# A change to a kernel

A Trainium2 kernel in Tile. Each change is traced through the code before it is run; then its result is given, and at the end why.

## The inputs

From the reference program:

~~~python
D_MODEL = 1024
BATCH = 1
SEQ = 256
DEPTH = 2
GRID_W = 64
CTX_LEN = 256
N_MIXERS = 2
N_A = (DEPTH + 1) // 2
N_B = DEPTH // 2
N_MOD = 9
D_FF = 2816
CONV_DIM = D_MODEL
CONV_W = 3
MLA_HEADS = 8
QK_NOPE = 128
QK_ROPE = 64
QK_HEAD = QK_NOPE + QK_ROPE
V_HEAD = 128
Q_LORA = 256
KV_LORA = 128
ROPE_BASE = 10000.0
QK_SCALE = QK_HEAD ** -0.5
Q_BLOCK = 128
EPS = 1e-6
kernel_name = "hybrid_shortconv_mla_macaron_dit"
_drawn_inputs = setup_inputs
def setup_inputs(seed: int = 0) -> dict:
    key = jax.random.key(seed)
    ks = jax.random.split(key, 24)
    f32 = jnp.float32
    def nrm(k, shape, scale):
        return jax.random.normal(k, shape, f32) * scale
    def gain(k, shape):
        return 1.0 + 0.1 * jax.random.normal(k, shape, f32)
    D = D_MODEL
    return {
        "x": nrm(ks[0], (BATCH, SEQ, D), 1.0),
        "c": nrm(ks[1], (BATCH, D), 1.0),
        "ctx": nrm(ks[2], (BATCH, CTX_LEN, D), 1.0),
        "c_ctx": nrm(ks[3], (D,), 1.0),
        "w_mod": nrm(ks[4], (DEPTH, D, N_MOD * D), 0.5 * D ** -0.5),
        "b_mod": nrm(ks[5], (DEPTH, N_MOD * D), 0.02),
        "g_norm": gain(ks[6], (DEPTH, 3, D)),
        "ffn_w1": nrm(ks[7], (DEPTH, 2, D, D_FF), D ** -0.5),
        "ffn_w3": nrm(ks[8], (DEPTH, 2, D, D_FF), D ** -0.5),
        "ffn_w2": nrm(ks[9], (DEPTH, 2, D_FF, D), D_FF ** -0.5),
        "sc_w_in": nrm(ks[10], (N_A, D, 3 * CONV_DIM), D ** -0.5),
        "sc_conv": nrm(ks[11], (N_A, CONV_W, CONV_DIM), CONV_W ** -0.5),
        "sc_w_out": nrm(ks[12], (N_A, CONV_DIM, D), CONV_DIM ** -0.5),
        "mla_w_a": nrm(ks[13], (N_B, D, Q_LORA + KV_LORA + QK_ROPE), D ** -0.5),
        "mla_g_qa": gain(ks[14], (N_B, Q_LORA)),
        "mla_w_uq": nrm(ks[15], (N_B, Q_LORA, MLA_HEADS * QK_HEAD), Q_LORA ** -0.5),
        "mla_g_kva": gain(ks[16], (N_B, KV_LORA)),
        "mla_w_ukv": nrm(ks[17], (N_B, KV_LORA, MLA_HEADS * (QK_NOPE + V_HEAD)), KV_LORA ** -0.5),
        "mla_g_q": gain(ks[18], (N_B, QK_HEAD)),
        "mla_g_k": gain(ks[19], (N_B, QK_HEAD)),
        "mla_w_o": nrm(ks[20], (N_B, MLA_HEADS * V_HEAD, D), (MLA_HEADS * V_HEAD) ** -0.5),
    }
def setup_inputs(seed=0):
    import zlib
    import numpy as np
    out = dict(_drawn_inputs(seed))
    spreads = {}
    factors = {'ctx': 3.897, 'mla_g_qa': 8.0, 'mla_g_kva': 8.0, 'mla_g_q': 8.0, 'mla_g_k': 8.0}
    for name, (base, spread) in spreads.items():
        noise = np.random.default_rng([zlib.crc32(name.encode()), seed]).standard_normal(out[name].shape)
        drawn = base * np.exp(spread * noise) if base else spread * noise
        out[name] = __import__('jax').numpy.asarray(drawn.astype(out[name].dtype))
    for name, factor in factors.items():
        out[name] = (out[name] * factor).astype(out[name].dtype)
    return out
~~~

## The kernel

This version passes the check below. Parts that the changes do not touch are left out, as marked.

~~~python
# ... lines 1 to 4 stand in the diff
from concourse import mybir
from concourse._compat import with_exitstack
F32 = mybir.dt.float32
F32R = mybir.dt.float32r
AF = mybir.ActivationFunctionType
ALU = mybir.AluOpType
AX = mybir.AxisListType
P = 128
D = 1024
ND = D // P
NLAT = 256
NCTX = 256
T = NLAT + NCTX
DEPTH = 2
NMOD = 9
DFF = 2816
NF = DFF // P
PARTS = ((0, 7), (7, 14), (14, 22))
GMAX = 8
HEADS = 8
QK_NOPE = 128
QK_ROPE = 64
QK_HEAD = QK_NOPE + QK_ROPE
V_HEAD = 128
Q_LORA = 256
# ... lines 30 to 36 stand in the diff
GRID_W = 64
ROPE_BASE = 10000.0
LAT = (0, NLAT)
CTX = (NLAT, T)
ALL = (0, T)
V_BMOD = 0
V_GN = V_BMOD + DEPTH * NMOD * ND
V_CONV = V_GN + DEPTH * 3 * ND
V_GQA = V_CONV + 3 * ND
V_GKVA = V_GQA + 2
V_GQN = V_GKVA + 1
V_GKN = V_GQN + 1
V_GQR = V_GKN + 1
V_GKR = V_GQR + 64
V_N = V_GKR + 64
NB = 3
RAWB = 2
MODB = 4
EARLY = ("gh", "gl", None, "gh")
NROW = 16
CP = 32
MOD_US = 8.0
WCOLS = 16 * P
NZ = NLAT + 2
ZCUT = 3
class Kern:
    def __init__(self, ctx, tc, a, out):
        self.ctx, self.tc, self.nc, self.a, self.out = ctx, tc, tc.nc, a, out
        pool = lambda name, bufs=1, **k: ctx.enter_context(tc.tile_pool(name=name, bufs=bufs, **k))
        self.const = pool("const")
        self.big = pool("big")
        self.wp = pool("wp", NB)
        self.rawp = pool("rawp", RAWB)
        self.tmp = pool("tmp", 2)
        self.psum = pool("psum", 8, space=bass.MemoryType.PSUM)
        self.n = 0
# ... lines 73 to 78 stand in the diff
        a = self.a
        u = []
        def ffn(l, s):
            for i, (f0, f1) in enumerate(PARTS):
                for f in range(f0, f1):
                    u.append((a["w13"][l, s, f], 16 * P))
                for d in range(ND // 2):
                    u.append((a[f"w2_{i}"][l, s, d], 2 * (f1 - f0) * P))
        ffn(0, 0)
        for ch in range(ND):
            u.append((a["cin_cu"][ch], 16 * P))
            u.append((a["cin_b"][ch], 8 * P))
        for i in range(ND // 2):
            u.append((a["cout"][i], 16 * P))
        ffn(0, 1)
        ffn(1, 0)
        u.append((a["waq"], ND * Q_LORA))
        u.append((a["wak"], ND * KR_N))
        for i in range(2):
            u.append((a["wuq"][i], HEADS * QK_HEAD))
        u.append((a["wukv"], 16 * P))
        for i in range(ND // 2):
            u.append((a["wo"][i], 16 * P))
        ffn(1, 1)
        self.units = u
        self.raw = {}
        self.ready = {}
# ... lines 106 to 116 stand in the diff
        return [self.wp.tile([P, WCOLS], F32R, tag=t, name=self.nm(t)) for t in ("wh", "wl")]
    def conv_unit(self, j, fine=False):
        if j >= len(self.units):
            return
        n = self.units[j][1]
        self.dma_to(j + 1)
        raw = self.raw.pop(j)
        h, l = self.wslot()
        step = n // (4 if fine else 2) // P * P
        for b0 in range(0, n, step):
            b1 = min(b0 + step, n)
            self.nc.scalar.copy(h[:, b0:b1], raw[:, b0:b1])
            self.nc.vector.tensor_tensor(
                l[:, b0:b1], raw[:, b0:b1], h[:, b0:b1].bitcast(F32), ALU.subtract
            )
        self.ready[j] = (h, l)
        if not self.hold:
            self.dma_to(j + 1 + RAWB)
    def take(self):
        i = self.pos
        self.pos += 1
        return (i,) + self.ready.pop(i)
    def done(self, u, fine=False):
        self.conv_unit(u[0] + NB, fine)
    def mm3(self, ps, c, u, b, x, k, start, stop):
        _, wh, wl = u
        xh, xl = x
        o = ps[:, c[0]:c[1]]
        b = slice(b * P, (b + 1) * P)
        mm = self.nc.tensor.matmul
        mm(o, wh[:, b], xh[:, k, c[0]:c[1]], start=start, stop=False)
        mm(o, wl[:, b], xh[:, k, c[0]:c[1]], start=False, stop=False)
        mm(o, wh[:, b], xl[:, k, c[0]:c[1]], start=False, stop=stop)
    def group(self, ps, c, u, b0, x, ks):
        for n, k in enumerate(ks):
            self.mm3(ps, c, u, b0 + k, x, k, n == 0, n == len(ks) - 1)
    def split(self, src, h, l, scale=None):
        if scale is None:
            self.nc.scalar.copy(h, src)
            self.nc.vector.tensor_tensor(l, src, h.bitcast(F32), ALU.subtract)
        else:
            self.nc.scalar.activation(h, src, AF.Copy, scale=scale)
            self.nc.vector.scalar_tensor_tensor(l, src, scale, h.bitcast(F32), ALU.mult, ALU.subtract)
    def mod_setup(self):
# ... lines 161 to 164 left out
        for l in range(DEPTH):
            for js in ((0, 1), (2,), (3, 4), (5,), (6, 7), (8,)):
                for c in range(ND):
                    for j in js:
                        self.mod_order.append((l, j, c))
# ... lines 170 to 173 left out
    def mod_dma_to(self, j):
        while self.mod_dma < min(j, len(self.mod_order)):
            i = self.mod_dma
            if i < 16 and EARLY[i // 4]:
                if i % 4 == 0:
                    self.early = self.big.tile([P, 4, D], F32, tag=EARLY[i // 4], name=self.nm("early"))
                t = self.early[:, i % 4, :]
            else:
                t = self.gp.tile([P, D], F32, tag="wm", name=self.nm("wm"), bufs=MODB)
            self.nc.sync.dma_start(t, self.a["wmod"][i])
            self.mod_tiles[i] = t
            self.mod_dma += 1
    def mod_step(self):
        if self.mod_pos >= len(self.mod_order):
            return
        nc = self.nc
        i = self.mod_pos
        self.mod_pos += 1
        l, j, c = self.mod_order[i]
        m = j * ND + c
        b = self.vec[:, V_BMOD + l * NMOD * ND + m:V_BMOD + l * NMOD * ND + m + 1]
        self.mod_dma_to(i + 1)
        w = self.mod_tiles.pop(i)
        for cond in range(2):
            o = self.mod[:, l, m, cond:cond + 1]
            junk = self.gp.tile([P, D], F32, tag="junk", name=self.nm("junk"), bufs=1)
            ins = nc.vector.tensor_tensor_reduce(
                junk, w, self.crow[:, cond, :], 1.0, 0.0, ALU.mult, ALU.add, o
            )
            self.tc.keep_in_program_order(ins)
        if not self.hold:
            self.mod_dma_to(i + 1 + MODB)
        src, dst = self.mod[:, l, m, :], self.fin[:, l, m, :]
        if j in (1, 4, 7):
            g = V_GN + (l * 3 + j // 3) * ND + c
            nc.vector.tensor_scalar(dst, src, b, 1.0, ALU.add, ALU.add)
            nc.vector.tensor_scalar(dst, dst, self.vec[:, g:g + 1], None, ALU.mult)
        elif j in (2, 8):
            nc.vector.tensor_scalar(dst, src, b, 0.5, ALU.add, ALU.mult)
        else:
            nc.vector.tensor_scalar(dst, src, b, None, ALU.add)
    def mod_rows(self, g):
        nc = self.nc
        ws = [self.mod_tiles.pop(4 * g + q) for q in range(4)]
        pr = self.mmps()
        for k in range(ND):
            for q, w in enumerate(ws):
# ... lines 221 to 232 stand in the diff
            nc.vector.tensor_tensor(dst, src[:, :, j, 0:2], v(V_BMOD + m), ALU.add)
            if j:
                nc.vector.scalar_tensor_tensor(dst, dst, 1.0, v(V_GN + 2 * g), ALU.add, ALU.mult)
    def mod_need(self, l, js):
        need = max(i for i, (a, j, c) in enumerate(self.mod_order) if a == l and j in js)
        while self.mod_pos <= need:
            self.mod_step()
    def f(self, l, j, c, cond):
        return self.fin[:, l, j * ND + c, cond:cond + 1]
    def bg(self, us, quiet=False):
        self.credit += us
        n = 0
        while self.credit >= MOD_US and not quiet and n < 3:
            self.credit -= MOD_US
            self.mod_step()
            n += 1
    def rsqrt(self, ss, n, w, out):
        nc = self.nc
        y = self.tmp.tile([P, T], F32, tag="t0", name=self.nm("ry"))
        m = self.tmp.tile([P, T], F32, tag="t1", name=self.nm("rm"))
        nc.scalar.activation(y[:, :w], ss, AF.Ln, bias=self.eps, scale=1.0 / n)
        nc.scalar.activation(y[:, :w], y[:, :w], AF.Exp, scale=-0.5)
        nc.vector.tensor_scalar(m[:, :w], ss, -0.5 / n, -0.5 * EPS, ALU.mult, ALU.add)
        q = self.tmp.tile([P, T], F32, tag="t2", name=self.nm("rq"), bufs=1)
        nc.vector.tensor_tensor(q[:, :w], y[:, :w], y[:, :w], ALU.mult)
        nc.vector.tensor_tensor(q[:, :w], q[:, :w], m[:, :w], ALU.mult)
        nc.vector.scalar_tensor_tensor(out, q[:, :w], 1.5, y[:, :w], ALU.add, ALU.mult)
    def square_acc(self, d, c):
        nc = self.nc
        sq = self.tmp.tile([P, T], F32, tag="sq", name=self.nm("sq"))
# ... lines 263 to 265 left out
        if d == 0:
            nc.gpsimd.tensor_copy(self.acc[:, c[0]:c[1]], sq[:, c[0]:c[1]])
        else:
            nc.gpsimd.tensor_tensor(
                self.acc[:, c[0]:c[1]], self.acc[:, c[0]:c[1]], sq[:, c[0]:c[1]], ALU.add
            )
        return sq
    def norm_stats(self, c, sq):
        nc = self.nc
        ss = self.mmps()
        o = ss[:, c[0]:c[1]]
        nc.tensor.matmul(o, self.ones, self.acc[:, c[0]:c[1]], start=True, stop=False)
        nc.tensor.matmul(o, self.ones, sq[:, c[0]:c[1]], start=False, stop=True)
        return ss
    def norm_apply(self, ss, c, l, j0, cond):
        w = c[1] - c[0]
        r = self.tmp.tile([P, T], F32, tag="rstd", name=self.nm("rstd"))
        self.rsqrt(ss[:, c[0]:c[1]], D, w, r[:, :w])
        for k in range(ND):
            self.norm_chunk(r[:, :w], c, l, j0, cond, k)
        return r[:, :w]
    def norm_chunk(self, r, c, l, j0, cond, k, t=None):
        nc = self.nc
        w = c[1] - c[0]
        if t is None:
            t = self.tmp.tile([P, T], F32, tag="t0", name=self.nm("nt"))[:, :w]
            nc.vector.tensor_tensor(t, self.h[:, k, c[0]:c[1]], r, ALU.mult)
        u = self.tmp.tile([P, T], F32, tag="t1", name=self.nm("nu"))[:, :w]
        sh, a = self.f(l, j0, k, cond), self.f(l, j0 + 1, k, cond)
        yh, yl = self.yh[:, k, c[0]:c[1]], self.yl[:, k, c[0]:c[1]]
        nc.scalar.activation(yh, t, AF.Identity, bias=sh, scale=a)
        nc.vector.tensor_scalar(u, t, a, sh, ALU.mult, ALU.add)
        nc.vector.tensor_tensor(yl, u, yh.bitcast(F32), ALU.subtract)
    def new_y(self):
        self.yh = self.big.tile([P, ND, T], F32R, tag="yh", name=self.nm("yh"))
        self.yl = self.big.tile([P, ND, T], F32R, tag="yl", name=self.nm("yl"))
        self.y = (self.yh, self.yl)
# ... lines 303 to 306 left out
    def residual(self, ps, d, c, l, j):
        for cond, r in ((0, LAT), (1, CTX)):
            lo, hi = max(c[0], r[0]), min(c[1], r[1])
            if lo < hi:
                hh = self.h[:, d, lo:hi]
                self.nc.vector.scalar_tensor_tensor(
                    hh, ps[:, lo:hi], self.f(l, j, d, cond), hh, ALU.mult, ALU.add
                )
    def out_pair(self, u, x, ks, l, j, nxt, ctx_on):
        nk = len(ks)
        ds = (ND - 2, ND - 1)
        for e, d in enumerate(ds):
            ps = self.mmps()
            self.group(ps, LAT, u, e * nk, x, ks)
            self.residual(ps, d, LAT, l, j)
            sq = self.square_acc(d, LAT)
        self.new_y()
        cps = [self.mmps(), self.mmps()] if ctx_on else []
        steps = [(e, n) for e in range(len(cps)) for n in range(nk)]
        cut = 3 * nk // 4
        for e, n in steps[:cut]:
            self.mm3(cps[e], CTX, u, e * nk + ks[n], x, ks[n], n == 0, n == nk - 1)
        ss = self.norm_stats(LAT, sq)
        for e, n in steps[cut:]:
            self.mm3(cps[e], CTX, u, e * nk + ks[n], x, ks[n], n == 0, n == nk - 1)
        self.tc.keep_in_program_order(
            self.nc.scalar.preload_act_table_set("natural_log_exp_and_others"))
        self.norm_apply(ss, LAT, nxt[0], nxt[1], 0)
        self.pending = None
        if ctx_on:
            for e, d in enumerate(ds):
                self.residual(cps[e], d, CTX, l, j)
                sq2 = self.square_acc(d, CTX)
            self.pending = lambda: self.norm_apply(self.norm_stats(CTX, sq2), CTX, nxt[0], nxt[1], 1)
    def in_first(self, lat, ctx):
        for k in range(ND):
            for f in lat:
                f(k)
            if k == 1 and self.pending is not None:
# ... lines 346 to 350 left out
    def by_k(self, c, ps, u, b0):
        return lambda k: self.mm3(ps, c, u, b0 + k, self.y, k, k == 0, k == ND - 1)
    def ffn_epi(self, p1, p3, g, f, w):
        nc = self.nc
        gh, gl = g
        s = self.tmp.tile([P, T], F32, tag="t3", name=self.nm("s"))
        nc.scalar.activation(s[:, :w], p1[:, :w], AF.Silu)
        nc.vector.tensor_tensor(s[:, :w], p3[:, :w], s[:, :w], ALU.mult)
        self.split(s[:, :w], gh[:, f, :w], gl[:, f, :w])
    def first_early(self, un, pss, g, l, j0):
        nc = self.nc
        def mms(ks):
            for k in ks:
                for u, pp in zip(un, pss):
                    for p, b in zip(pp, (0, ND)):
                        self.mm3(p, (0, NZ), u, b + k, self.z, k, k == 0, k == ND - 1)
        mms(range(ZCUT))
        ss = self.norm_stats(LAT, self.z_sq)
        self.tc.keep_in_program_order(
            nc.scalar.preload_act_table_set("natural_log_exp_and_others"))
        mms(range(ZCUT, ND))
        self.new_y()
        r = self.norm_apply(ss, LAT, l, j0, 0)
        for f, (p1, p3) in enumerate(pss):
            b = self.tmp.tile([P, 2], F32, tag="zb", name=self.nm("zb"))
            s = self.tmp.tile([P, T], F32, tag="t3", name=self.nm("zs"))[:, :NLAT]
            t = self.tmp.tile([P, T], F32, tag="sq", name=self.nm("zt"))[:, :NLAT]
            for i, p in enumerate((p1, p3)):
                nc.vector.tensor_copy(b[:, i:i + 1], p[:, NLAT:NLAT + 1])
            nc.vector.tensor_tensor(s, p1[:, :NLAT], r, ALU.mult)
            nc.scalar.activation(s, s, AF.Silu, bias=b[:, 0:1])
            nc.vector.tensor_tensor(t, p3[:, :NLAT], r, ALU.mult)
            nc.vector.scalar_tensor_tensor(s, t, b[:, 1:2], s, ALU.add, ALU.mult)
            self.split(s, g[0][:, f, :NLAT], g[1][:, f, :NLAT])
    def ffn(self, l, s, ctx_on, nxt, start=None, late=False):
        c = ALL if ctx_on else LAT
        w = c[1]
        us = w * 3 * ND / 2.37e3
        jg = 2 if s == 0 else 8
        for part, (f0, f1) in enumerate(PARTS):
            g = self.new_g()
            nf = f1 - f0
            first = 0
            if part == 0:
                first = 3 if start is not None else 2
                un, pss = [], []
                def more(n):
# ... lines 398 to 411 stand in the diff
                    if nxt is not None:
                        self.ffn_epi(p1, p3, g, f, w)
                    self.done(u)
            for f in range(first, nf):
                u = self.take()
                p1, p3 = self.mmps(), self.mmps()
                self.group(p1, c, u, 0, self.y, range(ND))
                self.group(p3, c, u, ND, self.y, range(ND))
                self.ffn_epi(p1, p3, g, f, w)
                self.done(u)
                self.bg(2 * us)
            self.mod_need(l, (jg,))
            end = part == len(PARTS) - 1
            ks = list(range(nf))
            held = []
            for i in range(ND // 2):
                u = self.take()
                if end and i == 0 and nxt is not None:
                    self.mod_need(*nxt[2])
                if end and late and i >= ND // 2 - 2:
                    for e in range(2):
                        ps = self.mmps()
                        self.group(ps, LAT, u, e * nf, g, ks)
                        self.residual(ps, 2 * i + e, LAT, l, jg)
                        sq = self.square_acc(2 * i + e, LAT)
                    held.append(u)
                    self.late = held, g, ks, jg, sq
                    continue
                if end and i == ND // 2 - 1 and nxt is not None:
# ... lines 441 to 443 left out
                for e in range(2):
                    d = 2 * i + e
                    ps = self.mmps()
                    self.group(ps, c, u, e * nf, g, ks)
                    self.residual(ps, d, c, l, jg)
                    if end:
                        if nxt is not None:
# ... lines 451 to 453 left out
                near = end and nxt is not None and i > 0
                self.done(u, near)
                self.bg(2 * us * nf / ND, near)
    def conv_epi(self, pc, pu, pb, z, ch):
        nc = self.nc
        cs = self.tmp.tile([P, T], F32, tag="t3", name=self.nm("cs"))
        cu = self.tmp.tile([P, T], F32, tag="t0", name=self.nm("cu"))
        o = self.tmp.tile([P, T], F32, tag="t1", name=self.nm("co"))
        nc.scalar.copy(cs, pc)
        nc.vector.tensor_tensor(cu, pu, cs, ALU.mult)
        w = lambda i: self.vec[:, V_CONV + i * ND + ch:V_CONV + i * ND + ch + 1]
        nc.scalar.activation(o, cu, AF.Copy, scale=w(1))
# ... lines 466 to 468 left out
        nc.vector.scalar_tensor_tensor(
            o3[:, :, 1:n], c3[:, :, 0:n - 1], w(0), o3[:, :, 1:n], ALU.mult, ALU.add
        )
        nc.vector.scalar_tensor_tensor(
            o3[:, :, 0:n - 1], c3[:, :, 1:n], w(2), o3[:, :, 0:n - 1], ALU.mult, ALU.add
        )
        nc.vector.tensor_tensor(o, pb, o, ALU.mult)
        self.split(o, z[0][:, ch, :], z[1][:, ch, :])
    def conv(self, l, nxt):
        z = self.new_g()
        for ch in range(ND):
            if ch != 1:
                ucu, ps = self.take(), [self.mmps() for _ in range(2)]
            else:
                ucu, ps = nxt_cu
            ub = self.take()
            ps.append(self.mmps())
            wb = ((ucu, 0), (ucu, ND), (ub, 0))
            if ch == 0:
                self.in_first([self.by_k(LAT, p, *w) for p, w in zip(ps, wb)], [])
                nxt_cu = self.take(), [self.mmps() for _ in range(2)]
                for p, b in zip(nxt_cu[1], (0, ND)):
                    self.group(p, LAT, nxt_cu[0], b, self.y, range(ND))
                self.in_first([], [self.by_k(CTX, p, *w) for p, w in zip(ps, wb)])
            else:
                for p, (u, b) in zip(ps, wb):
                    c = CTX if ch == 1 and u is ucu else ALL
                    self.group(p, c, u, b, self.y, range(ND))
            self.conv_epi(*ps, z, ch)
# ... lines 498 to 502 left out
        for i in range(ND // 2):
# ... lines 504 to 508 left out
            else:
                for e in range(2):
                    d = 2 * i + e
                    ps = self.mmps()
                    self.group(ps, ALL, u, e * ND, z, range(ND))
                    self.residual(ps, d, ALL, l, 5)
                    self.square_acc(d, ALL)
                self.bg(10.4, i > 0)
            self.done(u, i > 0)
    def rot(self, src, tt, tabs, out, nh):
        nc = self.nc
        n = nh * QK_ROPE
        z = self.tmp.tile([P, T], F32, tag="t3", name=self.nm("rz"))[:, :n]
        hv = lambda x: x.rearrange("p (h r) -> p h r", h=nh)
        tb = lambda t: t[:, tt:tt + 1, :].broadcast_to([P, nh, QK_ROPE])
        nc.vector.tensor_tensor(hv(out), hv(src), tb(tabs[0]), ALU.mult)
        nc.vector.tensor_tensor(hv(z), hv(src), tb(tabs[1]), ALU.mult)
        v4 = lambda x: x.rearrange("p (g e f) -> p g e f", e=2, f=QK_ROPE // 4)
        for e in range(2):
            o = v4(out)[:, :, e, :]
            nc.gpsimd.tensor_tensor(o, o, v4(z)[:, :, 1 - e, :], ALU.add)
    def tiny_rsqrt(self, ss, n, cols, mp):
# ... lines 531 to 533 left out
        nc.scalar.activation(y, ss, AF.Ln, bias=self.eps, scale=1.0 / n)
        nc.scalar.activation(y, y, AF.Exp, scale=-0.5)
# ... lines 536 to 540 left out
    def sumsq(self, src, nh, w, out, scale=1.0):
        nc = self.nc
        for i in range(nh):
            j = self.tmp.tile([P, T], F32, tag="t2", name=self.nm("sj"), bufs=1)
# ... lines 545 to 558 left out
    def mla(self, l, nxt, mp):
# ... lines 560 to 578 left out
        held, g, ks, jg, sq = self.late
        nk = len(ks)
        d0 = ND - 2 * len(held)
        cps = {}
# ... lines 583 to 603 left out
        ss = self.norm_stats(LAT, sq)
# ... lines 605 to 607 left out
        pc = [self.mmps() for _ in range(2)]
# ... lines 609 to 631 left out
            t = self.tmp.tile([P, T], F32, tag="t0", name=self.nm("ta"))
# ... lines 633 to 664 left out
        ss = self.norm_stats(CTX, sqs[ND - 1])
# ... lines 666 to 692 left out
        def q_norm(tt):
# ... lines 694 to 696 left out
            src = []
            for piece in range(2):
                t = self.tmp.tile([P, T], F32, tag="t1", name=self.nm("tn"))
# ... lines 700 to 705 left out
            t = self.tmp.tile([P, T], F32, tag="t0", name=self.nm("tr"))
# ... lines 707 to 722 left out
            t = self.tmp.tile([P, T], F32, tag="t0", name=self.nm("nt"))[:, :NCTX]
# ... lines 724 to 764 left out
        kv, src = [], {}
        def step(op, *n):
# ... lines 767 to 793 left out
            elif op == "H":
# ... lines 795 to 799 left out
        kts, pts, ps = {}, {}, {}
        def keys(j):
            kts[j] = kt = self.wslot()
            for i in range(3):
                tp = self.mmps()
                for tt in range(4):
                    if i < 2:
                        src = kn[:, tt, (2 * j + i) * P:(2 * j + i + 1) * P]
                    else:
                        src = self.h[:, 2 * tt + j // 2, NLAT + (j % 2) * P:NLAT + (j % 2 + 1) * P]
                    nc.tensor.transpose(tp[:, tt * P:(tt + 1) * P], src, self.ident)
                s = slice(i * T, (i + 1) * T)
                self.split(tp, kt[0][:, s], kt[1][:, s])
        def scores(i):
# ... lines 814 to 816 left out
            sl = slice(e * hp, (e + 1) * hp)
            ns = slice(e * T, (e + 1) * T)
            rs = slice(2 * T, 3 * T)
            qs = slice(qb * P, (qb + 1) * P)
            S = self.mmps()
            qn = [t[:, hd, qs] for t in q]
            qp = [t[sl, j, qs] for t in qr]
            mm(S, qn[0], kt[0][:, ns], start=True, stop=False)
            mm(S, qn[0], kt[1][:, ns], start=False, stop=False)
            mm(S, qn[1], kt[0][:, ns], start=False, stop=False)
            mm(S, qp[0], kt[0][sl, rs], start=False, stop=False)
            mm(S, qp[0], kt[1][sl, rs], start=False, stop=False)
            mm(S, qp[1], kt[0][sl, rs], start=False, stop=True)
            ps[i] = p = self.tmp.tile([P, T], F32, tag=("t0", "t1")[qb], name=self.nm("p"))
            st = small(4, "st")
            nc.vector.tensor_reduce(st[:, 0:1], S, AX.X, ALU.max, negate=True)
            nc.scalar.activation(p, S, AF.Exp, bias=st[:, 0:1], accum_out=st[:, 1:2])
            nc.vector.reciprocal(st[:, 2:3], st[:, 1:2])
            nc.vector.tensor_scalar(p, p, st[:, 2:3], None, ALU.mult)
        def probs(i):
            hd, qb = i // 2, i % 2
            j, e = hd // 2, hd % 2
            if i % 4 == 0:
                pts[j] = self.wslot()
            p = ps.pop(i)
            tp = self.mmps()
            for t in range(4):
                nc.tensor.transpose(tp[:, t * P:(t + 1) * P], p[:, t * P:(t + 1) * P], self.ident)
            qs = slice(qb * P, (qb + 1) * P)
            pv = [x[:, e * 4 * NLAT:(e + 1) * 4 * NLAT].rearrange("p (k t) -> p k t", k=4) for x in pts[j]]
            self.split(tp.rearrange("p (k t) -> p k t", k=4), pv[0][:, :, qs], pv[1][:, :, qs])
        def values(hd):
            j, e = hd // 2, hd % 2
            pv = [x[:, e * 4 * NLAT:(e + 1) * 4 * NLAT].rearrange("p (k t) -> p k t", k=4) for x in pts[j]]
            o = self.mmps()[:, :NLAT]
            vs = slice(hd * P, (hd + 1) * P)
# ... lines 853 to 856 left out
            self.split(o, ot[0][:, hd, :], ot[1][:, hd, :])
        for op in MLA_ORDER.split():
            step(op[0], *(int(x) for x in op[1:]))
        n = 2 * HEADS
        for i in range(n):
# ... lines 862 to 867 left out
            if i == n - 1:
                u = self.take()
                po = [self.mmps() for _ in range(2)]
                for e, p in enumerate(po):
                    for k in range(4):
                        self.mm3(p, LAT, u, e * ND + k, ot, k, k == 0, False)
            probs(i)
            if i == n - 5:
                first = kv[0][0] + 1
                self.conv_unit(first)
        values(HEADS - 1)
        for i in range(1, NB):
            self.conv_unit(first + i)
# ... lines 881 to 883 left out
        self.split(self.fin[:, l, js * ND:(js + 1) * ND, :], zh[:, :, NLAT:], zl[:, :, NLAT:])
        for i in range(ND // 2):
            if i:
                u = self.take()
            for e in range(2):
                d = 2 * i + e
                if i:
                    p = self.mmps()
                    self.group(p, LAT, u, e * ND, ot, range(ND))
                else:
                    p = po[e]
                    for k in range(4, ND):
                        self.mm3(p, LAT, u, e * ND + k, ot, k, False, k == ND - 1)
                self.residual(p, d, LAT, l, 5)
                self.split(self.h[:, d, :NLAT], zh[:, d, :NLAT], zl[:, d, :NLAT], self.f(l, ja, d, 0))
                self.z_sq = self.square_acc(d, LAT)
            self.done(u, i > 1)
    def build(self):
        nc, a = self.nc, self.a
        self.plan()
        self.cT = self.const.tile([P, ND, 2], F32, name="cT")
        self.vec = self.const.tile([P, V_N], F32, name="vec")
        self.cst = self.const.tile([P, P + 4 * QK_ROPE], F32, name="cst")
        self.ones = self.const.tile([P, P], F32, name="ones")
        self.eps = self.const.tile([P, 1], F32, name="eps")
        self.acc = self.const.tile([P, T], F32, name="acc")
        self.h = self.big.tile([P, ND, T], F32, tag="h", name="h")
# ... lines 911 to 929 stand in the diff
            self.cTp = gp.tile([P, ND, CP], F32, name="cTp")
# ... lines 931 to 937 stand in the diff
                if d == 0:
# ... lines 939 to 993 stand in the diff
            self.ffn(0, 1, True, (1, 0, (1, (0, 1))))
            self.ffn(1, 0, True, (1, 3, (1, (3, 4))), late=True)
            self.mod_need(1, (8,))
        with self.tc.tile_pool(name="mp", bufs=1) as mp:
            self.mla(1, (1, 6, (1, (6, 7))), mp)
            self.ffn(1, 1, False, None)
@with_exitstack
def tile_backbone(ctx: ExitStack, tc: tile.TileContext, a: dict, out: bass.AP):
    Kern(ctx, tc, a, out).build()
def _by_rows(l, j, c):
    return l == 0 and j < 2
def _tables():
    nf = QK_ROPE // 4
    t = np.arange(NLAT)
    pos = np.stack([t // GRID_W, t % GRID_W]).astype(np.float32)
    inv = (np.float32(ROPE_BASE) ** (-np.arange(nf, dtype=np.float32) / np.float32(nf))).astype(np.float32)
    cos = np.zeros((NLAT, QK_ROPE), np.float32)
# ... lines 1011 to 1020 left out
def layout(x, c, ctx, c_ctx, w_mod, b_mod, g_norm, ffn_w1, ffn_w3, ffn_w2,
           sc_w_in, sc_conv, sc_w_out, mla_w_a, mla_g_qa, mla_w_uq, mla_g_kva,
           mla_w_ukv, mla_g_q, mla_g_k, mla_w_o):
    C = np.ascontiguousarray
    o = {}
    o["hT"] = C(np.concatenate([x[0], ctx[0]], 0).T.reshape(ND, P, T).transpose(1, 0, 2))
    o["cc"] = C(np.concatenate([c[0], c_ctx])[None])
    o["cT"] = C(np.stack([c[0], c_ctx], 1).reshape(ND, P, 2).transpose(1, 0, 2))
    wn = w_mod.reshape(DEPTH, ND, P, NMOD, ND, P).transpose(0, 3, 4, 2, 1, 5)
    wm = w_mod.transpose(0, 2, 1).reshape(DEPTH, NMOD, ND, P, D)
    parts = []
    for l in range(DEPTH):
        for js in ((0, 1), (2,), (3, 4), (5,), (6, 7), (8,)):
            for ch in range(ND):
                for j in js:
                    nat = _by_rows(l, j, ch)
                    parts.append(wn[l, j, ch].reshape(P, D) if nat else wm[l, j, ch])
    o["wmod"] = np.stack(parts)
    w13 = np.stack([ffn_w1, ffn_w3], 2).reshape(DEPTH, 2, 2, ND, P, NF, P)
    o["w13"] = C(w13.transpose(0, 1, 5, 4, 2, 3, 6).reshape(DEPTH, 2, NF, P, 2 * ND * P))
    for i, (f0, f1) in enumerate(PARTS):
        w2 = ffn_w2[:, :, f0 * P:f1 * P].reshape(DEPTH, 2, f1 - f0, P, ND // 2, 2, P)
        o[f"w2_{i}"] = C(w2.transpose(0, 1, 4, 3, 5, 2, 6).reshape(DEPTH, 2, ND // 2, P, -1))
    ci = sc_w_in[0].reshape(ND, P, 3, ND, P)
    o["cin_cu"] = C(ci[:, :, 1:3].transpose(3, 1, 2, 0, 4).reshape(ND, P, 2 * ND * P))
    o["cin_b"] = C(ci[:, :, 0].transpose(2, 1, 0, 3).reshape(ND, P, ND * P))
    blocks = lambda w: w.reshape(ND, P, ND // 2, 2, P).transpose(2, 1, 3, 0, 4).reshape(ND // 2, P, 2 * ND * P)
    o["cout"] = C(blocks(sc_w_out[0]))
    o["wo"] = C(blocks(mla_w_o[0]))
    wa = mla_w_a[0].reshape(ND, P, Q_LORA + KR_N).transpose(1, 0, 2)
    o["waq"] = C(wa[:, :, :Q_LORA].reshape(P, ND * Q_LORA))
    o["wak"] = C(wa[:, :, Q_LORA:].reshape(P, ND * KR_N))
    uq = mla_w_uq[0].reshape(2, P, HEADS, QK_HEAD)
    o["wuq"] = C(np.concatenate(
        [uq[..., :QK_NOPE].reshape(2, P, -1), uq[..., QK_NOPE:].reshape(2, P, -1)], 2))
    ukv = mla_w_ukv[0].reshape(KV_LORA, HEADS, 2, P)
    o["wukv"] = C(ukv.transpose(0, 2, 1, 3).reshape(P, 16 * P))
# ... lines 1058 to 1060 left out
    o["vec"] = C(np.concatenate([
# ... lines 1062 to 1064 left out
    o["cst"] = C(_tables())
    return o
def kernel(**inputs):
    import concourse.bacc as _bacc
    from concourse.bass_utils import run_bass_kernel_spmd as _run
# ... lines 1070 to 1080 left out
    return np.ascontiguousarray(got.reshape(D, NLAT).T)[None]
~~~

## The check

Each version is built for the chip and then run in the instruction-level simulator with its race detector on. The run must end, and the outputs must be finite and agree with the reference within bounds. A version can fail by a data race, a semaphore race, a deadlock, NaN or inf, wrong values, a read of memory that it has not written, or a refusal by the build. The simulator fills memory that was never written with NaN and refuses most reads of bytes that still belong to an earlier tile. Tile gives a tile its slot at its first write; tiles of one tag take their slots in the order in which the code first writes them, while other ready work may be reordered; a deadlock over slots is found when the kernel is built. The race detector takes semaphore waits and drains, with what follows from them, as order. Queue order serves between TensorE's matmuls and transposes, except in the row-tile case below; on another engine it does not order a compute instruction's write after an earlier compute instruction's read, whatever the distance. It also counts as data races, when nothing orders them, two engines on one PSUM bank and 32-partition quadrant, reads included; two matmuls from different row tiles of one tiling mode into one bank and quadrant; and two Pool instructions in which different Q7 cores both read or both write the same 16 partitions, the cores being counted from each operand's start partition. A wait on an engine's compute instruction covers its earlier compute instructions. Most reads of SBUF or PSUM bytes last written under another tensor's name are refused, padding included.

## Change 1, to the kernel above

~~~diff
--- before.py
+++ after.py
@@ -1,4 +1,4 @@
-from contextlib import ExitStack
+from contextlib import ExitStack, contextmanager
 import numpy as np
 import concourse.bass as bass
 import concourse.tile as tile
@@ -30,7 +30,13 @@
 KV_LORA = 128
 QK_SCALE = QK_HEAD ** -0.5
 KR_N = KV_LORA + QK_ROPE
-FIRST_ORDER = """G0 U C0 C1 U S A0 A1 U T G1 C2 B0 B1 C3 A2 A3 B2 B3 G2 C4 A4 B4 C5 A5 B5 G3 Z C6 A6 B6 C7 A7 B7"""
+FIRST_ORDER = """
+g0 h00 r0 x0 h02 l00 f0 l02 Y0 U0 A00
+n1 a1 y1 h10 h12 l10 l12 A01 n2 n3 U1 A10 A11
+g1 r1 x1 h20 h22 U2 f1 a2 l20 l22 y2 A20 A21 a3 y3 h01 h03 l01 l03 n4 A02 A12 A22
+g2 r2 x2 f2 h11 h13 l11 l13 n5 a4 y4 A03 A13 A23 a5 y5 h21 h23 l21 l23 A04 A14 A24
+g3 r3 x3 f3 n6 a6 y6 n7 a7 y7 A05 A15 A25 m m Z A06 A07 A16 A17 A26 A27
+"""
 MLA_ORDER = """L0 Q01 Q00 Q02 L1 R N0 n0 n1 T1 Q12 T0 Q10 n2 n3 Q11 N1 X1 n4 n5 D0 n6 n7 D1 D2 D3 D4 D5 D6 O0 D7 U K00 L2 L3 K10 T2 T3 V0 X3 K20 K30 O1 V1 V2 V3 H K31 K21 K11 K01"""
 FILL = (5, 14, 1, 6, 0)
 EPS = 1e-6
@@ -73,6 +79,21 @@
     def nm(self, s):
         self.n += 1
         return f"{s}_{self.n}"
+    @contextmanager
+    def in_order(self):
+        traced = self.nc.cur_bb.bb.instructions
+        last = traced[-1]
+        yield
+        traced = self.nc.cur_bb.bb.instructions
+        at = next(k for k in reversed(range(len(traced))) if traced[k] is last) + 1
+        prev = {}
+        for i in traced[at:]:
+            if i.engine in prev:
+                self.tc.add_manual_dep(
+                    i, prev[i.engine],
+                    mybir.DependencyInfo(mybir.DependencyClass.NoSync, mybir.DependencyReason.DATA),
+                    reason="in_order")
+            prev[i.engine] = i.name
     def mmps(self):
         return self.psum.tile([P, T], F32, tag="mm", name=self.nm("mm"))
     def plan(self):
@@ -106,11 +127,17 @@
         self.pos = 0
         self.dma_pos = 0
         self.hold = True
-    def dma_to(self, j):
+    def dma_to(self, j, halves=False):
         while self.dma_pos < min(j, len(self.units)):
             ap, n = self.units[self.dma_pos]
             t = self.rawp.tile([P, WCOLS], F32, tag="raw", name=self.nm("raw"))
-            self.nc.sync.dma_start(t[:, :n], ap)
+            if halves:
+                d, s = [x.rearrange("p (e n) -> p e n", e=2) for x in (t[:, :n], ap)]
+                for i in range(2):
+                    b = slice(i * n // 4, (i + 1) * n // 4)
+                    self.nc.sync.dma_start(d[:, :, b], s[:, :, b])
+            else:
+                self.nc.sync.dma_start(t[:, :n], ap)
             self.raw[self.dma_pos] = t
             self.dma_pos += 1
     def wslot(self):
@@ -221,12 +248,19 @@
                 nc.tensor.matmul(
                     pr[q * CP:(q + 1) * CP, 0:P], self.cTp[:, k, :], w[:, k * P:(k + 1) * P],
                     start=k == 0, stop=k == ND - 1, tile_position=(0, q * CP))
-        row = self.tmp.tile([P, T], F32, tag="t2", name=self.nm("row"), bufs=1)[:, 0:P]
-        nc.scalar.copy(row, pr[:, 0:P])
+        self.mrow = pr
+    def mod_copy(self):
+        row = self.gp.tile([P, P], F32, tag="row", name=self.nm("row"), bufs=1)
+        self.nc.scalar.copy(row, self.mrow[:, 0:P])
+        self.mrow = row
+    def mod_turn(self):
         pc = self.mmps()
-        nc.tensor.transpose(pc[:, 0:P], row, self.ident)
-        src = pc[:, 0:P].rearrange("p (c j x) -> p c j x", c=2, j=2)
-        for j in range(2):
+        self.nc.tensor.transpose(pc[:, 0:P], self.mrow, self.ident)
+        self.mrow = pc
+    def mod_fin(self, g):
+        nc = self.nc
+        src = self.mrow[:, 0:P].rearrange("p (c j x) -> p c j x", c=2, j=2)
+        for j in (1, 0):
             m = j * ND + 2 * g
             v = lambda o: self.vec[:, o:o + 2].unsqueeze(2).broadcast_to([P, 2, 2])
             dst = self.fin[:, 0, m:m + 2, :]
@@ -398,14 +432,15 @@
                     for _ in range(n):
                         un.append(self.take())
                         pss.append((self.mmps(), self.mmps()))
-                more(2)
+                if start is None:
+                    more(2)
                 mk = lambda cc: [
                     self.by_k(cc, p, u, b) for u, pp in zip(un, pss) for p, b in zip(pp, (0, ND))
                 ]
                 if nxt is None:
                     self.first_early(un, pss, g, l, 6)
                 elif start is not None:
-                    start(lambda: mk(ALL), more)
+                    start(un, pss, more)
                 else:
                     self.in_first(mk(LAT), mk(CTX) if ctx_on else [])
                 for f, (u, (p1, p3)) in enumerate(zip(un, pss)):
@@ -911,19 +946,22 @@
         self.ident = self.cst[:, 0:P]
         self.cos = self.cst[:, P:P + 2 * QK_ROPE].rearrange("p (t r) -> p t r", t=2)
         self.sin = self.cst[:, P + 2 * QK_ROPE:].rearrange("p (t r) -> p t r", t=2)
-        cvec = self.rawp.tile([P, WCOLS], F32, tag="raw", name="cvec")
-        nc.sync.dma_start(cvec[0:1, :], a["cc"])
-        nc.sync.dma_start(self.cT, a["cT"])
-        nc.sync.dma_start(self.cst, a["cst"])
-        nc.sync.dma_start(self.vec, a["vec"])
         nc.gpsimd.memset(self.ones, 1.0)
         nc.gpsimd.memset(self.eps, EPS)
         with self.tc.tile_pool(name="gp", bufs=1) as gp:
             self.gp = gp
             self.mod_setup()
-            for i in range(4):
-                nc.sync.dma_start(self.h[:, 2 * i:2 * i + 2, :], a["hT"][:, 2 * i:2 * i + 2, :])
+            first = self.in_order()
+            first.__enter__()
+            cvec = self.rawp.tile([P, WCOLS], F32, tag="raw", name="cvec")
+            nc.sync.dma_start(self.cT, a["cT"])
+            nc.sync.dma_start(cvec[0:1, :], a["cc"])
+            for d in range(ND):
+                nc.sync.dma_start(self.h[:, d, :], a["hT"][:, d, :])
             self.mod_dma_to(4)
+            nc.sync.dma_start(self.vec, a["vec"])
+            nc.sync.dma_start(self.cst, a["cst"])
+            self.dma_to(1, True)
             self.dma_to(2)
             self.mod_dma_to(8)
             self.crow = gp.tile([P, 2, D], F32, name="crow")
@@ -931,7 +969,16 @@
             nc.vector.memset(self.cTp, 0.0)
             nc.scalar.activation(self.cTp[:, :, 0:2], self.cT, AF.Silu)
             self.new_y()
-            ss = self.mmps()
+            cf = self.crow.rearrange("p a b -> p (a b)")
+            cps = []
+            for i in range(4):
+                ps = self.mmps()
+                nc.tensor.matmul(ps, self.ones[0:1, :], cvec[0:1, i * 512:(i + 1) * 512], start=True, stop=True)
+                cps.append(ps)
+            def crow(i):
+                nc.scalar.activation(cf[:, i * 512:(i + 1) * 512], cps[i], AF.Silu)
+            crow(0)
+            crow(1)
             for d in range(ND):
                 sq = self.tmp.tile([P, T], F32, tag="sq", name=self.nm("sq"))
                 nc.scalar.activation(sq, self.h[:, d, :], AF.Square)
@@ -939,55 +986,97 @@
                     sq0 = sq
                 else:
                     nc.vector.tensor_tensor(self.acc, sq0 if d == 1 else self.acc, sq, ALU.add)
-            cf = self.crow.rearrange("p a b -> p (a b)")
-            for i in range(4):
-                ps = self.mmps()
-                nc.tensor.matmul(ps, self.ones[0:1, :], cvec[0:1, i * 512:(i + 1) * 512], start=True, stop=True)
-                nc.scalar.activation(cf[:, i * 512:(i + 1) * 512], ps, AF.Silu)
-            nc.tensor.matmul(ss, self.ones, self.acc, start=True, stop=True)
-            self.tc.keep_in_program_order(
-                nc.scalar.preload_act_table_set("natural_log_exp_and_others"))
+            ss = self.mmps()
             r = self.tmp.tile([P, T], F32, tag="rstd", name=self.nm("rstd"))
-            self.rsqrt(ss, D, T, r)
-            def chunk(k):
-                t = self.tmp.tile([P, T], F32, tag="t0", name=self.nm("nt"))
-                u = self.tmp.tile([P, T], F32, tag="t1", name=self.nm("nu"))
-                (nc.gpsimd if k else nc.vector).tensor_tensor(t, self.h[:, k, :], r, ALU.mult)
-                for cond, c in ((0, LAT), (1, CTX)):
+            ry, rm = [self.tmp.tile([P, T], F32, tag=t, name=self.nm("r")) for t in ("t0", "t1")]
+            rq = self.tmp.tile([P, T], F32, tag="t2", name=self.nm("rq"), bufs=1)
+            nc.scalar.preload_act_table_set("natural_log_exp_and_others")
+            halves = [slice(*c) for c in (LAT, CTX)]
+            for c in halves:
+                nc.tensor.matmul(ss[:, c], self.ones, self.acc[:, c], start=True, stop=True)
+            for c in halves:
+                nc.scalar.activation(ry[:, c], ss[:, c], AF.Ln, bias=self.eps, scale=1.0 / D)
+                nc.scalar.activation(ry[:, c], ry[:, c], AF.Exp, scale=-0.5)
+            nc.scalar.preload_act_table_set("silu_and_others")
+            crow(2)
+            crow(3)
+            nts = {}
+            nts[0] = self.tmp.tile([P, T], F32, tag="t0", name=self.nm("nt"))
+            for c in halves:
+                nc.vector.tensor_scalar(rm[:, c], ss[:, c], -0.5 / D, -0.5 * EPS, ALU.mult, ALU.add)
+                nc.vector.tensor_tensor(rq[:, c], ry[:, c], ry[:, c], ALU.mult)
+                nc.vector.tensor_tensor(rq[:, c], rq[:, c], rm[:, c], ALU.mult)
+                nc.vector.scalar_tensor_tensor(r[:, c], rq[:, c], 1.5, ry[:, c], ALU.add, ALU.mult)
+            for c in halves:
+                nc.vector.tensor_tensor(nts[0][:, c], self.h[:, 0, c], r[:, c], ALU.mult)
+            nus = {}
+            def nt(k):
+                nts[k] = self.tmp.tile([P, T], F32, tag="t0", name=self.nm("nt"))
+                nc.vector.tensor_tensor(nts[k], self.h[:, k, :], r, ALU.mult)
+            def nu(k):
+                u = nus[k] = self.tmp.tile([P, T], F32, tag="t1", name=self.nm("nu"))
+                for cond, c in enumerate(halves):
                     nc.scalar.activation(
-                        u[:, c[0]:c[1]], t[:, c[0]:c[1]], AF.Identity,
+                        u[:, c], nts[k][:, c], AF.Identity,
                         bias=self.f(0, 0, k, cond), scale=self.f(0, 1, k, cond))
-                self.split(u, self.yh[:, k, :], self.yl[:, k, :])
+                nc.scalar.copy(self.yh[:, k, :], u)
+            def yl(k):
+                nc.vector.tensor_tensor(self.yl[:, k, :], nus[k], self.yh[:, k, :].bitcast(F32), ALU.subtract)
             order = FIRST_ORDER.split()
-            units = [0]
-            def unit():
-                self.conv_unit(units[0], True)
-                units[0] += 1
-            def run(ops, groups=None, more=None):
+            raws = {}
+            def piece(op, j, p):
+                b = slice(p * 512, (p + 1) * 512)
+                if j not in raws:
+                    self.dma_to(j + 1)
+                    raws[j] = self.raw.pop(j), self.wslot()
+                    self.ready[j] = tuple(raws[j][1])
+                raw, (h, l) = raws[j]
+                if op == "h":
+                    nc.scalar.copy(h[:, b], raw[:, b])
+                else:
+                    nc.vector.tensor_tensor(l[:, b], raw[:, b], h[:, b].bitcast(F32), ALU.subtract)
+            def run(ops, un=None, pss=None, more=None):
                 for op in ops:
-                    k = int(op[1:] or 0)
-                    if op[0] == "G":
-                        if k < 2:
-                            self.dma_to(k + 3)
-                            self.mod_dma_to(4 * k + 12)
+                    k = int(op[1:2] or 0)
+                    k2 = int(op[2:3] or 0)
+                    o = op[0]
+                    if o == "g":
                         self.mod_rows(k)
-                    elif op[0] == "U":
-                        unit()
-                    elif op[0] == "C":
-                        chunk(k)
-                    elif op[0] == "A":
-                        for f in groups()[:4]:
-                            f(k)
-                    elif op[0] == "T":
+                        if k == 0:
+                            self.dma_to(3)
+                            self.mod_dma_to(16)
+                    elif o == "r":
+                        self.mod_copy()
+                    elif o == "x":
+                        self.mod_turn()
+                    elif o == "f":
+                        self.mod_fin(k)
+                    elif o == "m":
+                        self.mod_step()
+                    elif o in "hl":
+                        piece(o, k, k2)
+                    elif o == "n":
+                        nt(k)
+                    elif o == "a":
+                        nu(k)
+                    elif o == "y":
+                        yl(k)
+                    elif o == "Y":
+                        for cond, c in ((0, LAT), (1, CTX)):
+                            self.norm_chunk(r[:, c[0]:c[1]], c, 0, 0, cond, 0, nts[0][:, c[0]:c[1]])
+                    elif o == "U":
                         more(1)
-                    elif op[0] == "B":
-                        for f in groups()[4:]:
-                            f(k)
-                    elif op[0] == "Z":
+                    elif o == "A":
+                        for c in (LAT, CTX) if k2 == 0 and k == 0 else (ALL,):
+                            for p, b in zip(pss[k], (0, ND)):
+                                self.mm3(p, c, un[k], b + k2, self.y, k2, k2 == 0, k2 == ND - 1)
+                    elif o == "Z":
                         self.hold = False
-            cut = order.index("S")
+            cut = next(i for i, o in enumerate(order) if o[0] == "U")
             run(order[:cut])
-            start = lambda groups, more: run(order[cut + 1:], groups, more)
+            def start(un, pss, more):
+                run(order[cut:], un, pss, more)
+                first.__exit__(None, None, None)
             self.pending = None
             self.ffn(0, 0, True, (0, 3, (0, (3, 4))), start)
             self.conv(0, (0, 6, (0, (6, 7))))
~~~

### Trace

1. Hunks in order.
- Import: adds `contextmanager`.
- `FIRST_ORDER`: new script of piecewise ops on units 0 to 2.
- `in_order`: chains every traced instruction to the previous one on its engine, by NoSync edges.
- `dma_to`: optional split of one unit into two DMAs (pool `rawp`, tag `raw`).
- `mod_rows`: cut into rows, copy, turn and fin; new tile tag `row` in `gp`.
- `ffn`: `start(un, pss, more)`, with `more(2)` only when there is no `start`.
- Build, first part: `cvec` and the loads move inside the ordered block.
- Build, second part: the four `crow` matmuls move ahead of the squares; `ss`, `rsqrt` and the chunk work are rewritten by halves.
- `piece`, `run`, `start`: 512-column conversion of raw weights, and matmuls by unit and k.

2. Legality of new operands. `dma_to(1, True)`, n = 2048: `(e n)` with e=2 gives rows of 1024, and the slices are 0:512 and 512:1024, so all 2048 columns are written. `row` is `[P, P]` F32, 512 bytes per partition in `gp`, small growth. `mod_copy` reads PSUM on ScalarE, which is allowed. The transpose takes an SBUF row. `mod_fin` reads PSUM as one tensor input, with `v(...)` from SBUF. Legal.

3. Are bytes of a unit written before they are read by matmul? Unit columns are w1 k0..7 at 0:1024 and w3 at 1024:2048. Pieces 0 and 2 carry k=0..3, pieces 1 and 3 carry k=4..7. A00..A03 follow h00, h02, l00, l02. A04 follows h01, h03, l01, l03. A14 follows h11, h13, l11, l13. A24 follows h21, h23, l21, l23. Each `A` op therefore has its columns.

4. Order of `yh` chunks: `Y0` writes k=0; y1..y7 precede A?1..A?7 in the string (y7 stands before A05, hence before A07). `f0` precedes `Y0`, `f1` precedes `a2`, `f2` precedes `a4`, `f3` precedes `a6`. The fin columns for chunks 2g and 2g+1 are in place. `nus` and `nts` are filled before use.

5. tmp slots under a fixed order, two each for t0 and t1. t0: ry, nts0, then n1 takes ry's slot after the last read of `ry` in the `r` computation. n2 needs nts0, last read in `Y0`, earlier. n3 needs nts1, read by a1, earlier. n4 needs nts2 (a2, earlier). n5 needs nts3 (a3). n6 and n7 need nts4 and nts5 (a4, a5). t1: rm, two `Y0` tiles, then one per `a`, each read by the `y` of the same number before the next `a`. Nothing cyclic.

6. PSUM, 8 slots of one bank. The four `cps` and `ss` are read before `run` needs more than the three remaining. At g1: units 0 and 1 hold 4, `pr` and `pc` make 6. U2 adds 2, first written at A20, after f1. At g2 and g3: 6 plus 2 is 8. It fits.

7. Raw slots, `RAWB = 2`. First writes in trace order: `cvec`, raw0 (`self.dma_to(1, True)`), raw1 (`self.dma_to(2)`), raw2 (`self.dma_to(3)` at g0). raw1 needs the slot of `cvec`. Its last readers are the four `ones[0:1, :]` matmuls, traced later but on TensorE, where they need only `ones`, `cvec` and PSUM. Nothing on TensorE before them waits on raw1. Closed.

8. raw2: which slot can it have? raw0 and raw1 hold both. raw0's readers are `h00 h02 l00 l02` and `h01 h03 l01 l03`. raw1's are `h10 h12 l10 l12` and `h11 h13 l11 l13`. A slot is released only after all accessors of its tile. The script's third line reads `g1 r1 x1 h20 h22 U2 f1 a2 l20 l22 y2 A20 A21 a3 y3 h01 h03 l01 l03`. So `h20` is traced before `h01`, and both are `nc.scalar.copy(h[:, b], raw[:, b])` on ScalarE.

9. May the scheduler still place `h01` ahead of `h20`? The block from `first.__enter__()` to `first.__exit__` covers `run(order[cut:], ...)`, called inside `start`. `in_order` records for every instruction `self.tc.add_manual_dep(i, prev[i.engine], ...)`, so `h01` follows, through `a2` and `a3`, after `h20` on ScalarE. The edges are added at exit, before scheduling, which happens on leaving the TileContext.

10. The cycle: `h20` needs raw2's DMA. That DMA needs the slot of raw0 or raw1. raw0 needs `h01`, `h03`, `l01`, `l03`; raw1 needs `h11`, `h13`, `l11`, `l13` in the fourth line. All the ScalarE ones come after `h20` by the chain. Neither slot can become free.

11. Does another route supply raw2? `piece` calls `self.dma_to(j + 1)`, but `dma_pos` is already 3, and either way the tile is `self.rawp.tile(..., tag="raw")`, from the same two slots. `EARLY` tiles and `wslot` are other tags. The old code converted whole units by `conv_unit`, so raw0 was finished before unit 2 was converted. The interleaving removed that.

12. If the edges were read the other way round, they would run against the data dependences (r0 before g0 across engines, a copy before its source), and also give a cycle.

13. Weight slots: `wslot` has NB=3 per tag, for units 0, 1 and 2. No additional wait.

14. Remaining place: A00 runs `for c in (LAT, CTX)` with `k2 == 0` as start for both halves of one bank. The Trainium skill states, under PSUM, that a start matmul clears the written bits of the whole 2 KiB bank on the quadrants it writes. The CTX start clears the LAT bits of `p1` and `p3`. A01 over ALL with start=False then overwrites columns 0:256 and drops the k=0 share of unit 0's latent columns. On a chip that gives finite wrong numbers.

15. `mod_rows` interleaves starts too, but in separate quadrants (q*32), and the `ss` halves are each a single matmul with no later accumulation. Neither is touched by the bit clear.

16. Weighing: the slot cycle of steps 8 to 10 holds on every schedule and is met when the kernel is built. The lost k=0 share of step 14 would come only in a run. The forecast is that the build finds a deadlock over the `raw` slots, with unit 0's wrong partial sum standing behind it.

Verdict before the run: it deadlocks (chance of passing: 4 in 100).

### Result

The version deadlocked.

~~~text
DeadlockException: Deadlock detected!
Tile raw_26_213 (needed by I-214, InstDMACopy from kernel.py::140) is waiting for a slot of tag 'raw' of pool 'rawp' (bufs=2); all of that tag's slots are held by raw_2_105, raw_3_108.
If the tiles on a line above must be live at the same time, raise bufs= for their tag or give some of them another tag.
  line 1166, in kernel: with tile.TileContext(nc) as tc:
~~~

## Trying a fix

Steps 8 to 10 found this fault: `raw_2` and `raw_3` are units 0 and 1, and `raw_26` is unit 2's load, I-214. The repair here finishes one raw tile before `h20`. Step 14's lost k=0 share is mended too, by dropping the second start.

~~~diff
--- before.py
+++ after.py
@@ -34,5 +34,5 @@
 g0 h00 r0 x0 h02 l00 f0 l02 Y0 U0 A00
 n1 a1 y1 h10 h12 l10 l12 A01 n2 n3 U1 A10 A11
-g1 r1 x1 h20 h22 U2 f1 a2 l20 l22 y2 A20 A21 a3 y3 h01 h03 l01 l03 n4 A02 A12 A22
+h01 h03 l01 l03 g1 r1 x1 h20 h22 U2 f1 a2 l20 l22 y2 A20 A21 a3 y3 n4 A02 A12 A22
 g2 r2 x2 f2 h11 h13 l11 l13 n5 a4 y4 A03 A13 A23 a5 y5 h21 h23 l21 l23 A04 A14 A24
 g3 r3 x3 f3 n6 a6 y6 n7 a7 y7 A05 A15 A25 m m Z A06 A07 A16 A17 A26 A27
@@ -1070,5 +1070,5 @@
                         for c in (LAT, CTX) if k2 == 0 and k == 0 else (ALL,):
                             for p, b in zip(pss[k], (0, ND)):
-                                self.mm3(p, c, un[k], b + k2, self.y, k2, k2 == 0, k2 == ND - 1)
+                                self.mm3(p, c, un[k], b + k2, self.y, k2, k2 == 0 and c is not CTX, k2 == ND - 1)
                     elif o == "Z":
                         self.hold = False
~~~

Unit 0's last four pieces need only its own load, so its slot frees before `h20`, and the loads queued behind unit 2 can follow. With `RAWB = 2` kept, no space is added. In A00 the LAT start clears the bank's bits, so the CTX matmul without start overwrites, and A01 then adds to both halves. The remaining risk is another slot wait or race, hidden so far by the failed build. Chance of passing: 84 in 100.

The patched version passed the check.

The run confirms that the patched version builds and agrees with the reference; it was not run on a chip. Both hunks ran together, so neither is proven alone. The patch cures both faults and keeps the interleaving and both halves of A00. Unit 0's last four pieces lose their later place and now precede `g1`. Just before `h20`, after `x1`, would also break the cycle.

## Why change 1 failed

The rule is that a slot is freed only after every accessor of its tile. It comes from Tile's release of each tile. Before the change `conv_unit` converted a whole unit at a time, so unit 0's raw tile had its last read before unit 2 was converted. The patch restores that for unit 0 alone, while unit 1 still shares the two slots with unit 2.

The second fault has its own rule, from the PSUM page of the Trainium skill. A start matmul clears the written bits of its whole bank on the quadrants it writes, and leaves the data. A matmul without start overwrites where the bit is clear and adds where it is set.

On a chip. The build stops while the instructions are being ordered, so no program exists and nothing reaches a chip.

The trace in hindsight. The forecast of a deadlock was right, and steps 8 to 10 decided it. The closed doubts on `tmp` and PSUM slots are borne out by the patched version, which builds with those counts unchanged. Step 14 named a second fault, the CTX start over the LAT sum in one bank. No run showed it alone, because the build stopped first.

To carry over. When a change pins each engine to program order and splits a buffer's reads into pieces, check for every load beyond `bufs` that all accesses to the older buffer whose slot it takes can finish without an instruction that waits for the new load. The wait may be direct, through an engine's fixed order, or through another engine.
